# A change to a kernel

A Trainium2 kernel in Tile. Each change is traced through the code before it is run; then its result is given, and at the end why.

## The inputs

From the reference program:

~~~python
D_MODEL = 1024
BATCH = 1
SEQ = 1024
DEPTH = 1
D_CONV = D_MODEL
CONV_A_WIDTH = 31
D_RNN = 1536
N_RNN_HEADS = 16
RNN_HEAD_DIM = D_RNN // N_RNN_HEADS
CONV_B_WIDTH = 4
LRU_C = 8.0
D_FF = 4 * D_MODEL
EPS = 1e-6
SPLITS = (D_CONV, D_CONV, D_RNN, D_RNN, D_MODEL, D_MODEL)
D_IN = sum(SPLITS)
CHUNK = 64
GROUP_W = 512
N_GROUPS = 3
D_MIX = N_GROUPS * GROUP_W
H_A = 4
DH_A = GROUP_W // H_A
CONV_K = 4
POOL_WINDOWS = (2, 4, 8, 16)
N_POOL = len(POOL_WINDOWS)
DC_B = GROUP_W // N_POOL
H_C = 4
DH_C = GROUP_W // H_C
N_MEM = 256
_SIZES = (2 * GROUP_W, GROUP_W, GROUP_W, GROUP_W, 2 * H_A, GROUP_W, GROUP_W, GROUP_W, GROUP_W)
N_IN = sum(_SIZES)
_OFFS = tuple(int(v) for v in np.cumsum(_SIZES)[:-1])
_drawn_inputs = setup_inputs
def setup_inputs(seed=0):
    out = dict(first_inputs(seed))
    for name, value in second_inputs(seed + 1).items():
        if name != "x":
            out[name + "_2"] = value
    return out
def setup_inputs(seed=0):
    import zlib
    import numpy as np
    out = dict(_drawn_inputs(seed))
    spreads = {}
    factors = {'g_mix': 4.681,
     'conv_a_b': 3.622,
     'ln_g': 16.255,
     'ln_b': 26.858,
     'b_rg_a': 8.0,
     'b_rg_x': 8.0,
     'g_mlp': 3.041,
     'conv_b_2': 40.015,
     'mem_norm_g_2': 8.0,
     'mlstm_norm_g_2': 4.378,
     'pool_scale_2': 4.824}
    for name, (base, spread) in spreads.items():
        noise = np.random.default_rng([zlib.crc32(name.encode()), seed]).standard_normal(out[name].shape)
        drawn = base * np.exp(spread * noise) if base else spread * noise
        out[name] = __import__('jax').numpy.asarray(drawn.astype(out[name].dtype))
    for name, factor in factors.items():
        out[name] = (out[name] * factor).astype(out[name].dtype)
    return out
~~~

## The kernel

This version passes the check below.

~~~python
from contextlib import ExitStack
import numpy as np
import concourse.bass as bass
import concourse.tile as tile
from concourse import mybir
F32 = mybir.dt.float32
F32R = mybir.dt.float32r
AF = mybir.ActivationFunctionType
ALU = mybir.AluOpType
AX = mybir.AxisListType
P = 128
S = 1024
HALF = 512
D = 1024
EPS = 1e-6
KC = D // P
N_RNN = 16
HEAD = 96
N_MEM = 256
SCALE = 128.0 ** -0.5
V_COLS = (
    ("g_mix", 8), ("b_in", 56), ("conv_a_b", 8), ("ln_g", 8), ("ln_b", 8),
    ("conv_b_b", 12), ("b_rg_a", 16), ("b_rg_x", 16), ("lam", 16), ("g_mlp", 8),
    ("norm_g_2", 8), ("conv_b_2", 8), ("mlstm_norm_g_2", 4), ("pool_scale_2", 4),
    ("mem_norm_g_2", 8), ("g_final", 8), ("final_norm_g_2", 8), ("conv_a_w", 8 * 31), ("conv_b_w", 12 * 4), ("conv_w_2", 8 * 4),
    ("gate_b", 1), ("inv_count", 16),
)
V_OFF = {}
_o = 0
for _n, _c in V_COLS:
    V_OFF[_n] = _o
    _o += _c
V_TOTAL = _o
RNN_ORDER = np.concatenate([np.concatenate([np.arange(HEAD) + (4 * g + j) * HEAD, np.arange(32) + (4 * g + 3) * HEAD + 32 * j])
                            for g in range(4) for j in range(3)])
IN_ORDER = np.concatenate([np.arange(2048), 2048 + RNN_ORDER, 3584 + RNN_ORDER, np.arange(5120, 7168)])
class Act:
    def __init__(self, n):
        self.n = n
        self.h = {}
        self.l = {}
    def H(self, hf, k):
        return self.h[hf, k // 2][:, k % 2, :]
    def L(self, hf, k):
        return self.l[hf, k // 2][:, k % 2, :]
class Builder:
    def __init__(self, nc, tc, io, out):
        self.nc, self.tc, self.io, self.out = nc, tc, io, out
        self.n = 0
    def name(self, s):
        self.n += 1
        return f"{s}_{self.n}"
    def page(self, tag, dt=F32, shape=(P, S)):
        return self.pages.tile(list(shape), dt, tag=tag, name=self.name(tag))
    def roll(self, dt=F32, shape=(P, S)):
        return self.rolls.tile(list(shape), dt, tag="roll", name=self.name("roll"))
    def tmp(self, tag, dt=F32, shape=(P, HALF)):
        return self.tmps[tag].tile(list(shape), dt, tag=tag, name=self.name(tag))
    def load(self, src, tag="ld"):
        t = self.tmp(tag)
        self.nc.sync.dma_start(t, src)
        return t
    def small(self, shape=(P, 1), tag="small"):
        return self.smalls.tile(list(shape), F32, tag=tag, name=self.name(tag))
    def psum(self, shape=(P, HALF), tag="pm"):
        return self.psums[tag].tile(list(shape), F32, tag=tag, name=self.name(tag))
    def vec(self, name, i=0, n=1):
        o = V_OFF[name] + i
        return self.pv[:, o:o + n]
    def urgent(self):
        return self.tc.high_priority(offset=URGENT)
    def weight(self, src, cols=1024):
        nc = self.nc
        with self.tc.high_priority(offset=W_AHEAD):
            st = self.wst.tile([P, cols], F32, tag="wst", name=self.name("wst"))
            nc.sync.dma_start(st, src)
            h = self.wh.tile([P, cols], F32R, tag="wh", name=self.name("wh"))
            nc.scalar.activation(h, st, AF.Copy)
            l = self.wl.tile([P, cols], F32R, tag="wl", name=self.name("wl"))
            nc.vector.tensor_tensor(l, st, h.bitcast(F32), ALU.subtract)
        return h, l
    def mm3(self, ps, terms, ordered=False):
        n = len(terms) * 3
        i = 0
        if ordered:
            for aH, aL, bH, bL in terms:
                for a, b in ((aL, bH), (aH, bL), (aH, bH)):
                    self.nc.tensor.matmul(ps, a, b, start=i == 0, stop=i == n - 1)
                    i += 1
            return
        for aH, aL, bH, bL in terms:
            for a, b in ((aL, bH), (aH, bL)):
                self.nc.tensor.matmul(ps, a, b, start=i == 0, stop=i == n - 1)
                i += 1
        for aH, aL, bH, bL in terms:
            self.nc.tensor.matmul(ps, aH, bH, start=i == 0, stop=i == n - 1)
            i += 1
    def split(self, srcap, H, L):
        self.nc.scalar.activation(H, srcap, AF.Copy)
        self.nc.vector.tensor_tensor(L, srcap, H.bitcast(F32), ALU.subtract)
    def ct(self, w, act, hf, ordered=False):
        h, l = w
        ps = self.psum()
        self.mm3(ps, [(h[:, k * P:(k + 1) * P], l[:, k * P:(k + 1) * P], act.H(hf, k), act.L(hf, k))
                      for k in range(KC)], ordered)
        return ps
    def act_pages(self, act, hf, pr, tag):
        act.h[hf, pr] = self.page(f"{tag}h{hf}{pr}", F32R, (P, 2, HALF))
        act.l[hf, pr] = self.page(f"{tag}l{hf}{pr}", F32R, (P, 2, HALF))
    def ext_pages(self, act, hf, pr, e):
        act.h[hf, pr] = self.page(f"e{e}", F32R, (P, 2, HALF))
        act.l[hf, pr] = self.page(f"e{e + 2}", F32R, (P, 2, HALF))
    def square_sum(self, acc, x, scale=1.0, eng=None):
        nc = self.nc
        sq = self.tmp("row" if acc is None else "c", shape=(P, x.shape[-1]))
        nc.scalar.activation(sq, x, AF.Square, scale=scale)
        if acc is None:
            return sq
        (eng or nc.vector).tensor_tensor(acc, acc, sq, ALU.add)
        return acc
    def spread(self, acc, const):
        n = acc.shape[-1]
        h, l = self.tmp("c", F32R, (P, n)), self.tmp("c", F32R, (P, n))
        self.split(acc, h, l)
        ps = self.psum((P, n), "pa")
        self.nc.tensor.matmul(ps, const, l, start=True, stop=False)
        self.nc.tensor.matmul(ps, const, h, start=False, stop=True)
        return ps
    def rsqrt(self, v, eps, tag="c", out=None):
        nc, V = self.nc, self.nc.vector
        n = v.shape[-1]
        y, t = self.tmp(tag, shape=(P, n)), self.tmp(tag, shape=(P, n))
        if eps:
            nc.scalar.activation(y, v, AF.Ln, bias=self.epsc if eps == EPS else self.eps2c)
        else:
            nc.scalar.activation(y, v, AF.Ln)
        nc.scalar.activation(y, y, AF.Exp, scale=-0.5)
        if eps:
            V.scalar_tensor_tensor(t, v, eps, y, ALU.add, ALU.mult)
        else:
            V.tensor_tensor(t, v, y, ALU.mult)
        V.scalar_tensor_tensor(t, t, -0.5, y, ALU.mult, ALU.mult)
        out = y if out is None else out
        V.scalar_tensor_tensor(out, t, 1.5, y, ALU.add, ALU.mult)
        return out
    def scaled(self, act, hf, xs, g, rs, tag="act"):
        for k in range(KC):
            if k % 2 == 0:
                self.act_pages(act, hf, k // 2, tag)
            t = self.tmp("c")
            self.nc.vector.scalar_tensor_tensor(t, xs[k], g[:, k:k + 1], rs, ALU.mult, ALU.mult)
            self.split(t, act.H(hf, k), act.L(hf, k))
    def setup(self):
        nc = self.nc
        c = self.consts
        self.pv = c.tile([P, V_TOTAL], F32, name="pv")
        nc.sync.dma_start(self.pv, self.io["pv"])
        self.ident = c.tile([P, P], F32, name="ident")
        nc.gpsimd.memset(self.ident, 0.0)
        nc.gpsimd.affine_select(self.ident, self.ident, pattern=[[-1, P]], compare_op=ALU.not_equal, fill=1.0,
                                base=0, channel_multiplier=1)
        self.epsc = c.tile([P, 1], F32, name="epsc")
        nc.gpsimd.memset(self.epsc, EPS)
        self.eps2c = c.tile([P, 1], F32, name="eps2c")
        nc.gpsimd.memset(self.eps2c, EPS * EPS)
        ones = self.tmp("c", shape=(P, P))
        nc.gpsimd.memset(ones, 1.0)
        for n, f in (("mean_d", 1.0 / D), ("mean_h", 1.0 / P), ("ones_r", 1.0)):
            t = c.tile([P, P], F32R, name=n)
            nc.scalar.activation(t, ones, AF.Copy, scale=f)
            setattr(self, n, t)
        self.gg = c.tile([P, KC], F32, name="gg")
        nc.vector.tensor_tensor(self.gg, self.vec("g_final", 0, KC), self.vec("norm_g_2", 0, KC), ALU.mult)
    def softplus_lam(self):
        nc, V = self.nc, self.nc.vector
        lam = self.vec("lam", 0, N_RNN)
        c = self.consts
        def t(n):
            return c.tile([P, N_RNN], F32, name=n)
        ab, y, w, w2, acc, rec = t("sp_ab"), t("sp_y"), t("sp_w"), t("sp_w2"), t("sp_acc"), t("sp_rec")
        nc.scalar.activation(ab, lam, AF.Abs)
        nc.scalar.activation(y, ab, AF.Exp, scale=-1.0)
        V.tensor_scalar(rec, y, 2.0, None, ALU.add)
        V.reciprocal(rec, rec)
        V.tensor_tensor(w, y, rec, ALU.mult)
        V.tensor_tensor(w2, w, w, ALU.mult)
        V.tensor_scalar(acc, w2, 1.0 / 19.0, 1.0 / 17.0, ALU.mult, ALU.add)
        for k in range(7, 0, -1):
            V.tensor_tensor(acc, acc, w2, ALU.mult)
            V.tensor_scalar(acc, acc, 1.0 / (2 * k + 1), None, ALU.add)
        V.tensor_tensor(acc, acc, w2, ALU.mult)
        V.tensor_scalar(acc, acc, 1.0, None, ALU.add)
        V.tensor_tensor(acc, acc, w, ALU.mult)
        V.tensor_scalar(ab, lam, -1.0, 0.0, ALU.mult, ALU.max)
        V.scalar_tensor_tensor(acc, acc, 2.0, ab, ALU.mult, ALU.add)
        self.sp8 = t("sp8")
        V.tensor_scalar(self.sp8, acc, 8.0, None, ALU.mult)
        self.nsp8 = t("nsp8")
        V.tensor_scalar(self.nsp8, acc, -8.0, None, ALU.mult)
    def norm1(self):
        nc, V = self.nc, self.nc.vector
        self.h = Act(KC)
        self.raw = Act(KC)
        x = [self.page(f"x{k}") for k in range(KC)]
        g = self.vec("g_mix", 0, KC)
        self.a_first = {}
        rs = []
        for hf in range(2):
            sl = slice(hf * HALF, (hf + 1) * HALF)
            acc = None
            for k in range(KC):
                xk = x[k][:, sl]
                nc.sync.dma_start(xk, self.io["x"][k][:, sl])
                if k % 2 == 0:
                    th, tl = (f"e{k // 2}", f"e{4 + k // 2}") if hf == 0 else (f"acth1{k // 2}", f"actl1{k // 2}")
                    self.raw.h[hf, k // 2] = self.page(th, F32R, (P, 2, HALF))
                    self.raw.l[hf, k // 2] = self.page(tl, F32R, (P, 2, HALF))
                H, L = self.raw.H(hf, k), self.raw.L(hf, k)
                nc.scalar.activation(H, xk, AF.Copy, scale=g[:, k:k + 1])
                V.scalar_tensor_tensor(L, xk, g[:, k:k + 1], H.bitcast(F32), ALU.mult, ALU.subtract)
                acc = self.square_sum(acc, xk)
            t = self.tmp("row")
            self.rsqrt(self.spread(acc, self.mean_d), EPS, out=t)
            rs.append(t)
            self.branch_a_raw(hf, rs[hf])
            if hf == 0:
                self.scaled(self.h, 0, [t[:, sl] for t in x], g, rs[0])
        self.scaled(self.h, 1, [t[:, sl] for t in x], g, rs[1])
    def branch_a_raw(self, hf, rs):
        nc, V = self.nc, self.nc.vector
        sl = slice(hf * HALF, (hf + 1) * HALF)
        for c in range(2):
            if hf == 0:
                wv = self.weight(self.io["w_in"][c])
                wg = self.weight(self.io["w_in"][8 + c])
                self.a_first[c] = (wv, wg, self.roll())
            wv, wg, u = self.a_first[c]
            psg = self.ct(wg, self.raw, hf, c == 0 and hf == 0)
            sg = self.tmp("b")
            V.tensor_tensor(sg, psg, rs, ALU.mult)
            nc.scalar.activation(sg, sg, AF.Sigmoid, bias=self.vec("b_in", 8 + c))
            psv = self.ct(wv, self.raw, hf, c == 0 and hf == 0)
            t = self.tmp("b")
            V.tensor_tensor(t, psv, rs, ALU.mult)
            V.scalar_tensor_tensor(u[:, sl], t, self.vec("b_in", c), sg, ALU.add, ALU.mult)
    def branch_a_pair(self, c0):
        nc = self.nc
        us = [self.page(f"e{4 + c}") if c < 4 else self.roll() for c in (c0, c0 + 1)]
        ws = [(self.weight(self.io["w_in"][c]), self.weight(self.io["w_in"][8 + c])) for c in (c0, c0 + 1)]
        for hf in range(2):
            sl = slice(hf * HALF, (hf + 1) * HALF)
            for c, u, (wv, wg) in zip((c0, c0 + 1), us, ws):
                psg = self.ct(wg, self.h, hf)
                sg = self.tmp("b")
                nc.scalar.activation(sg, psg, AF.Sigmoid, bias=self.vec("b_in", 8 + c))
                psv = self.ct(wv, self.h, hf)
                nc.vector.scalar_tensor_tensor(u[:, sl], psv, self.vec("b_in", c), sg, ALU.add, ALU.mult)
        for c, u in zip((c0, c0 + 1), us):
            self.uc[c] = self.page(f"e{c}")
            self.conv_a(c, u, self.uc[c])
    def conv_a(self, c, u, uc):
        V = self.nc.vector
        def w(s):
            return self.vec("conv_a_w", c * 31 + 30 - s)
        step = CONV_STEP
        for s in range(31):
            with self.tc.high_priority(offset=-step * s):
                if s == 0:
                    self.nc.scalar.activation(uc, u, AF.Identity, scale=w(0), bias=self.vec("conv_a_b", c))
                else:
                    V.scalar_tensor_tensor(uc[:, s:], u[:, :S - s], w(s), uc[:, s:], ALU.mult, ALU.add)
    def branch_b_in(self, c, j, v_d):
        nc, V = self.nc, self.nc.vector
        w = self.weight(self.io["w_in"][16 + c])
        xb = self.page("x6")
        for hf in range(2):
            ps = self.ct(w, self.h, hf)
            nc.scalar.activation(xb[:, hf * HALF:(hf + 1) * HALF], ps, AF.Identity, bias=self.vec("b_in", 16 + c))
        v = self.page("x7")
        def wt(s):
            return self.vec("conv_b_w", c * 4 + 3 - s)
        nc.scalar.activation(v, xb, AF.Identity, scale=wt(0), bias=self.vec("conv_b_b", c))
        for s in range(1, 4):
            V.scalar_tensor_tensor(v[:, s:], xb[:, :S - s], wt(s), v[:, s:], ALU.mult, ALU.add)
        for hf in range(2):
            nc.sync.dma_start(v_d[hf][32 * j:32 * j + 32, :], v[HEAD:P, hf * HALF:(hf + 1) * HALF])
        vh = self.page(f"x{j}", F32R)
        vl = self.page(f"x{3 + j}", F32R)
        self.split(v, vh, vl)
        return vh, vl
    def branch_b(self, g, filler):
        nc, V, A, G = self.nc, self.nc.vector, self.nc.scalar, self.nc.gpsimd
        hv = (slice(0, HALF), slice(HALF, S))
        rows = slice(0, HEAD)
        v_d = [self.tmp("ld") for _ in range(2)]
        vs = [self.branch_b_in(3 * g + j, j, v_d) for j in range(3)]
        filler()
        w = self.weight(self.io["w_rg"][g])
        extra = []
        for hf in range(2):
            h, l = self.tmp("row", F32R), self.tmp("row", F32R)
            self.split(v_d[hf][rows, :], h[rows, :], l[rows, :])
            extra.append((h, l))
        gl_d = [self.tmp("c") for _ in range(2)]
        for n in range(4):
            hd = 4 * g + n
            src = [(vs[n][0][rows, sl], vs[n][1][rows, sl]) if n < 3 else (extra[hf][0][rows, :], extra[hf][1][rows, :])
                   for hf, sl in enumerate(hv)]
            gate, a, m, gl = [], [], [], []
            for hf in range(2):
                for i, bname in ((0, "b_rg_a"), (1, "b_rg_x")):
                    ps = self.psum(tag="pa")
                    o = slice((2 * n + i) * P, (2 * n + i + 1) * P)
                    self.mm3(ps, [(w[0][rows, o], w[1][rows, o], *src[hf])])
                    t = self.tmp("a")
                    A.activation(t[rows, :], ps[rows, :], AF.Sigmoid, bias=self.vec(bname, hd)[rows, :])
                    gate.append(t)
            for hf in range(2):
                t = self.tmp("a")
                A.activation(t[rows, :], gate[2 * hf][rows, :], AF.Exp, scale=self.nsp8[rows, hd:hd + 1])
                a.append(t)
            for hf in range(2):
                r = gate[2 * hf][rows, :]
                A.activation(r, r, AF.Tanh, scale=self.sp8[rows, hd:hd + 1])
            for hf in range(2):
                t = self.tmp("c")
                A.activation(t[rows, :], a[hf][rows, :], AF.Square)
                V.scalar_tensor_tensor(gate[2 * hf][rows, :], t[rows, :], 1.0, gate[2 * hf][rows, :], ALU.add, ALU.mult)
                m.append(gate[2 * hf])
            for hf in range(2):
                A.activation(m[hf][rows, :], m[hf][rows, :], AF.Sqrt)
            V.memset(m[0][rows, 0:1], 1.0)
            if n < 3:
                c = 3 * g + n
                wgb = self.weight(self.io["w_in"][28 + c])
                for hf in range(2):
                    psb = self.ct(wgb, self.h, hf)
                    t = self.tmp("b")
                    b = self.vec("b_in", 28 + c)
                    with self.urgent():
                        A.activation(t[rows, :], psb[rows, :], AF.Gelu_apprx_tanh, bias=b[rows, :])
                        A.activation(gl_d[hf][32 * n:32 * n + 32, :], psb[HEAD:P, :], AF.Gelu_apprx_tanh, bias=b[HEAD:P, :])
                    gl.append(t)
            else:
                gl = gl_d
            prev = None
            for hf in range(2):
                r, i_, gt = (self.tmp('c')[rows, :] if n < 3 else None), gate[2 * hf + 1][rows, :], gl[hf][rows, :]
                if n < 3:
                    G.tensor_tensor(r, src[hf][0].bitcast(F32), src[hf][1].bitcast(F32), ALU.add)
                else:
                    r = v_d[hf][rows, :]
                G.tensor_tensor(i_, i_, r, ALU.mult)
                V.tensor_tensor(i_, i_, m[hf][rows, :], ALU.mult)
                V.tensor_tensor_scan(i_, a[hf][rows, :], i_, 0.0 if prev is None else prev[:, HALF - 1:HALF], ALU.mult, ALU.add)
                prev = i_
                G.tensor_tensor(gt, gt, i_, ALU.mult)
                if n < 3:
                    nc.sync.dma_start(self.p_dram[3 * g + n][hf][0:HEAD, :], gt)
                else:
                    for j in range(3):
                        nc.sync.dma_start(self.p_dram[3 * g + j][hf][HEAD:P, :], gl[hf][32 * j:32 * j + 32, :])
    def sig_chunk(self, c, hfs=(0, 1), w=None):
        nc = self.nc
        w = w or self.weight(self.io["w_in"][40 + c])
        for hf in hfs:
            ps = self.ct(w, self.h, hf)
            t = self.tmp("b")
            nc.scalar.activation(t, ps, AF.Sigmoid, bias=self.vec("b_in", 40 + c))
            nc.sync.dma_start(self.sig_dram[c][hf], t)
        return w
    def ln_stats(self, hf):
        nc, V, A = self.nc, self.nc.vector, self.nc.scalar
        sl = slice(hf * HALF, (hf + 1) * HALF)
        acc = self.tmp("row")
        V.tensor_tensor(acc, self.uc[0][:, sl], self.uc[1][:, sl], ALU.add)
        for c in range(2, 8):
            V.tensor_tensor(acc, acc, self.uc[c][:, sl], ALU.add)
        pm = self.spread(acc, self.mean_d)
        acc = None
        for c in range(8):
            x = self.uc[c][:, sl]
            V.tensor_tensor(x, x, pm, ALU.subtract)
            acc = self.square_sum(acc, x)
        rstd = self.rsqrt(self.spread(acc, self.mean_d), EPS)
        for c in range(8):
            x = self.uc[c][:, sl]
            V.tensor_tensor(x, x, rstd, ALU.mult)
            A.activation(x, x, AF.Silu, scale=self.vec("ln_g", c), bias=self.vec("ln_b", c))
    def ln_apply(self, hf):
        sl = slice(hf * HALF, (hf + 1) * HALF)
        for c in range(8):
            if c % 2 == 0:
                self.act_pages(self.u, hf, c // 2, "act")
            self.split(self.uc[c][:, sl], self.u.H(hf, c), self.u.L(hf, c))
    def mixer_in(self):
        self.uc = {}
        n_s = (0, 2, 4, 8, 12)
        for r in range(4):
            if r == 0:
                for c in range(2):
                    self.uc[c] = self.page(f"e{c}")
                    self.conv_a(c, self.a_first[c][2], self.uc[c])
            if r < 3:
                self.branch_a_pair(2 * r + 2)
            sig = list(range(n_s[r], n_s[r + 1]))
            self.branch_b(r, lambda: [self.sig_chunk(c) for c in sig[:2]])
            for c in sig[2:]:
                self.sig_chunk(c)
        self.u = Act(KC)
        for hf in range(2):
            self.ln_stats(hf)
        ws = [self.sig_chunk(12 + i, (0,)) for i in range(4)]
        self.ln_apply(0)
        for i in range(4):
            self.sig_chunk(12 + i, (1,), ws[i])
        self.ln_apply(1)
    def load_split(self, act, hf, srcs, first, tag, ld="ld"):
        for i, src in enumerate(srcs):
            k = first + i
            if k % 2 == 0:
                if k < 8:
                    self.act_pages(act, hf, k // 2, tag)
                else:
                    self.ext_pages(act, hf, k // 2, hf * 4 + k // 2 - 4)
            t = self.load(src, ld)
            self.split(t, act.H(hf, k), act.L(hf, k))
    def mixer_out(self):
        nc, V, A = self.nc, self.nc.vector, self.nc.scalar
        m1 = [None] * 8
        ws = {}
        def ya(c, hf):
            if c not in ws:
                ws[c] = self.weight(self.io["w_a_out"][c])
            if m1[c] is None:
                m1[c] = self.page(f"x{c}")
            sg = self.load(self.sig_dram[c][hf])
            ps = self.ct(ws[c], self.u, hf)
            V.tensor_tensor(m1[c][:, hf * HALF:(hf + 1) * HALF], ps, sg, ALU.mult)
        for b in range(2):
            for hf in range(2):
                for c in range(4 * b, 4 * b + 4):
                    ya(c, hf)
        p = Act(12)
        mx = Act(8)
        for hf in range(2):
            self.load_p(p, hf)
        for pr in range(4):
            w0 = self.weight(self.io["w_b_out"][3 * pr])
            w1 = self.weight(self.io["w_b_out"][3 * pr + 1])
            w2 = self.weight(self.io["w_b_out"][3 * pr + 2])
            for hf in range(2):
                for j, w in ((0, w0), (1, w1)):
                    c = 2 * pr + j
                    sg = self.load(self.sig_dram[8 + c][hf])
                    ps = self.psum()
                    terms = [(w[0][:, k * P:(k + 1) * P], w[1][:, k * P:(k + 1) * P], p.H(hf, k), p.L(hf, k))
                             for k in range(8)]
                    o = j * 512
                    terms += [(w2[0][:, o + k * P:o + (k + 1) * P], w2[1][:, o + k * P:o + (k + 1) * P],
                               p.H(hf, 8 + k), p.L(hf, 8 + k)) for k in range(4)]
                    self.mm3(ps, terms)
                    t = self.tmp("b")
                    V.tensor_tensor(t, ps, sg, ALU.mult)
                    ms = m1[c][:, hf * HALF:(hf + 1) * HALF]
                    V.tensor_tensor(ms, ms, t, ALU.add)
        for hf in range(2):
            for c in range(8):
                if c % 2 == 0:
                    self.act_pages(mx, hf, c // 2, "act")
                self.split(m1[c][:, hf * HALF:(hf + 1) * HALF], mx.H(hf, c), mx.L(hf, c))
        return mx
    def load_p(self, p, hf):
        self.load_split(p, hf, [self.p_dram[c][hf] for c in range(12)], 0, "act", "a")
    def out_proj(self, mx):
        nc, V = self.nc, self.nc.vector
        self.x1 = [None] * 8
        h2 = Act(KC)
        acc = [None, None]
        for b in range(2):
            ws = [self.weight(self.io["w_o"][4 * b + i]) for i in range(4)]
            for hf in range(2):
                sl = slice(hf * HALF, (hf + 1) * HALF)
                for i in range(4):
                    c = 4 * b + i
                    if hf == 0:
                        self.x1[c] = self.page(f"x{c}")
                    xr = self.load(self.io["x"][c][:, sl])
                    ps = self.ct(ws[i], mx, hf)
                    V.tensor_tensor(self.x1[c][:, sl], ps, xr, ALU.add)
                    acc[hf] = self.square_sum(acc[hf], self.x1[c][:, sl])
                if b == 1:
                    rs = self.rsqrt(self.spread(acc[hf], self.mean_d), EPS)
                    self.scaled(h2, hf, [t[:, sl] for t in self.x1], self.vec("g_mlp", 0, KC), rs)
        return h2
    def ct4(self, w, j, act, hf, first=0, cols=slice(0, HALF)):
        ps = self.psum((P, cols.stop - cols.start))
        h, l = w
        self.mm3(ps, [(h[:, j * HALF + k * P:j * HALF + (k + 1) * P], l[:, j * HALF + k * P:j * HALF + (k + 1) * P],
                       act.H(hf, first + k)[:, cols], act.L(hf, first + k)[:, cols]) for k in range(4)])
        return ps
    def mlp(self, h2):
        nc, V, A = self.nc, self.nc.vector, self.nc.scalar
        h3 = Act(KC)
        for e in range(8):
            if e == 6:
                self.mem = self.mem_norm()
            f = Act(4)
            ws = [self.weight(self.io["w_1"][4 * e + i]) for i in range(4)]
            for hf in range(2):
                for pr in range(2):
                    self.ext_pages(f, hf, pr, hf * 4 + pr)
                for i in range(4):
                    ps = self.ct(ws[i], h2, hf, e == 0 and i == 0)
                    t = self.tmp("b")
                    with self.urgent():
                        A.activation(t, ps, AF.Relu)
                    t2 = self.tmp("b")
                    V.tensor_tensor(t2, t, t, ALU.mult)
                    self.split(t2, f.H(hf, i), f.L(hf, i))
            w2 = [self.weight(self.io["w_2"][4 * e + i]) for i in range(4)]
            for hf in range(2):
                sl = slice(hf * HALF, (hf + 1) * HALF)
                acc1 = acc2 = None
                for c in range(8):
                    ps = self.ct4(w2[c // 2], c % 2, f, hf)
                    x = self.x1[c][:, sl]
                    with self.urgent():
                        V.tensor_tensor(x, ps, x, ALU.add)
                    if e == 7:
                        acc1 = self.square_sum(acc1, x)
                        acc2 = self.square_sum(acc2, x, self.vec("g_final", c), nc.gpsimd)
                if e == 7:
                    V.scalar_tensor_tensor(acc2, acc1, EPS, acc2, ALU.mult, ALU.add)
                    rs = self.rsqrt(self.spread(acc2, self.mean_d), EPS * EPS)
                    self.scaled(h3, hf, [t[:, sl] for t in self.x1], self.gg, rs)
                    rs1 = self.rsqrt(self.spread(acc1, self.mean_d), EPS, out=acc1)
                    with self.tc.high_priority(offset=-LATE):
                        for c in range(8):
                            x = self.x1[c][:, sl]
                            V.scalar_tensor_tensor(x, x, self.vec("g_final", c), rs1, ALU.mult, ALU.mult)
                            nc.sync.dma_start(self.x_dram[c][hf], x)
        return h3
    def gates(self, h3):
        nc, V, A, G = self.nc, self.nc.vector, self.nc.scalar, self.nc.gpsimd
        w = self.weight(self.io["w_in_2"][32])
        gb = V_OFF["gate_b"]
        self.acol = self.consts.tile([P, 8, 4], F32, name="acol")
        last = None
        for hf in range(2):
            sl = slice(hf * HALF, (hf + 1) * HALF)
            ig, lf, y, u, z = [self.tmp("a", shape=(4, HALF)) for _ in range(5)]
            ps = self.ct(w, h3, hf)
            V.tensor_scalar(ig, ps[0:4, :], self.pv[0:4, gb:gb + 1], None, ALU.add)
            V.tensor_scalar(lf, ps[32:36, :], self.pv[32:36, gb:gb + 1], None, ALU.add)
            A.activation(y, lf, AF.Abs)
            A.activation(y, y, AF.Exp, scale=-1.0)
            V.tensor_scalar(u, y, 1.0, None, ALU.add)
            A.activation(z, u, AF.Ln)
            V.scalar_tensor_tensor(y, u, -1.0, y, ALU.add, ALU.subtract)
            A.activation(u, z, AF.Exp, scale=-1.0)
            V.tensor_tensor(u, u, y, ALU.mult)
            V.tensor_tensor(z, z, u, ALU.subtract)
            V.scalar_tensor_tensor(lf, lf, 0.0, z, ALU.min, ALU.subtract)
            V.tensor_tensor_scan(u, lf, lf, last[:, 0:1] if hf else 0.0, ALU.add, ALU.bypass)
            V.tensor_tensor(ig, ig, u, ALU.subtract)
            V.tensor_tensor_scan(y, ig, ig, last[:, 1:2] if hf else 0.0, ALU.max, ALU.max)
            if hf == 0:
                last = self.consts.tile([4, 2], F32, name="scan_last")
                V.tensor_copy(last[:, 0:1], u[:, HALF - 1:HALF])
                V.tensor_copy(last[:, 1:2], y[:, HALF - 1:HALF])
            nc.sync.dma_start(self.rows_dram[0][hf], y)
            V.tensor_tensor(u, u, y, ALU.add)
            A.activation(u, u, AF.Exp, scale=-1.0)
            nc.sync.dma_start(self.rows_dram[1][hf], u)
            pt = self.psum((P, 4, 4), "pa")
            for j in range(4):
                nc.tensor.transpose(pt[:, j, :], ig[:, j * P:(j + 1) * P], self.ident[:4, :4])
            V.tensor_copy(self.acol[:, hf * 4:hf * 4 + 4, :], pt)
    def qk_proj(self, h, h3, tags):
        nc, V, A = self.nc, self.nc.vector, self.nc.scalar
        qk = []
        for i, c in enumerate((h, 4 + h)):
            w = self.weight(self.io["w_in_2"][c])
            raw = self.page(tags[2 * i + 1])
            for hf in range(2):
                ps = self.ct(w, h3, hf)
                A.activation(raw[:, hf * HALF:(hf + 1) * HALF], ps, AF.Copy)
            cv = self.roll()
            def wt(s):
                return self.vec("conv_w_2", c * 4 + 3 - s)
            V.tensor_scalar(cv, raw, wt(0), self.vec("conv_b_2", c), ALU.mult, ALU.add)
            for s in range(1, 4):
                V.scalar_tensor_tensor(cv[:, s:], raw[:, :S - s], wt(s), cv[:, s:], ALU.mult, ALU.add)
            A.activation(cv, cv, AF.Silu)
            H = self.page(tags[2 * i], F32R)
            L = self.page(tags[2 * i + 1], F32R)
            self.split(cv, H, L)
            qk += [H, L]
        return qk
    def v_proj(self, hp, h3, tags):
        nc, V, A = self.nc, self.nc.vector, self.nc.scalar
        ws = [self.weight(self.io["w_v_2"][2 * hp + g]) for g in range(2)]
        vh = [self.page(t, F32R, (P, 4, 256)) for t in tags[:2]]
        vl = [self.page(t, F32R, (P, 4, 256)) for t in tags[2:]]
        for t2 in range(4):
            hf = t2 // 2
            ps = self.psum((P, 2, 256))
            for j in range(2):
                sl = slice((t2 % 2 * 2 + j) * P, (t2 % 2 * 2 + j + 1) * P)
                self.mm3(ps[:, j, :], [(h3.H(hf, k)[:, sl], h3.L(hf, k)[:, sl],
                                        ws[k // 4][0][:, (k % 4) * 256:(k % 4 + 1) * 256],
                                        ws[k // 4][1][:, (k % 4) * 256:(k % 4 + 1) * 256]) for k in range(KC)])
            o = slice(t2 % 2 * 2, t2 % 2 * 2 + 2)
            self.split(ps, vh[hf][:, o, :], vl[hf][:, o, :])
        def get(h, j):
            o = slice((h % 2) * P, (h % 2 + 1) * P)
            return vh[j // 4][:, j % 4, o], vl[j // 4][:, j % 4, o]
        return get
    def oz_proj(self, h, h3):
        A, V = self.nc.scalar, self.nc.vector
        wo = self.weight(self.io["w_in_2"][8 + h])
        wz = self.weight(self.io["w_in_2"][12 + h])
        r = []
        for hf in range(2):
            so = self.tmp("b")
            A.activation(so, self.ct(wo, h3, hf), AF.Sigmoid)
            sz = self.tmp("b")
            A.activation(sz, self.ct(wz, h3, hf), AF.Silu)
            r.append((so, sz))
        return r
    def mlstm_attn(self, h, qk, v, oz):
        nc, V, A, G = self.nc, self.nc.vector, self.nc.scalar, self.nc.gpsimd
        qH, qL, kH, kL = qk
        M = nc.tensor.matmul
        for hf in range(2):
            sl = slice(hf * HALF, (hf + 1) * HALF)
            so, sz = oz[hf]
            mb = self.tmp("row")
            nc.sync.dma_start(mb, self.rows_dram[0][hf][h:h + 1, :].partition_broadcast(P))
            num = self.psum(tag="pa")
            acc = None
            nt = 4 * hf + 4
            for j in range(nt):
                d0 = max(0, j * P - hf * HALF)
                n0 = min(d0, 256)
                tr = slice(hf * HALF + n0, (hf + 1) * HALF)
                ss = slice(j * P, (j + 1) * P)
                s = self.psum(tag="pa")
                self.mm3(s[:, n0:], [(kH[:, ss], kL[:, ss], qH[:, tr], qL[:, tr])])
                e = self.tmp("a")
                V.tensor_scalar(e[:, n0:], mb[:, n0:], self.acol[:, j, h:h + 1], 0.0, ALU.subtract, ALU.max)
                A.activation(e[:, n0:], e[:, n0:], AF.Exp, scale=-1.0)
                if j >= 4 * hf:
                    w = d0 + P - n0
                    G.affine_select(e[:, n0:n0 + w], e[:, n0:n0 + w], pattern=[[1, w]], compare_op=ALU.is_ge,
                                    fill=0.0, base=n0 - d0, channel_multiplier=-1)
                V.scalar_tensor_tensor(e[:, n0:], s[:, n0:], SCALE, e[:, n0:], ALU.mult, ALU.mult)
                pH = self.tmp("a", F32R)
                pL = self.tmp("a", F32R)
                self.split(e[:, n0:], pH[:, n0:], pL[:, n0:])
                if acc is None:
                    acc = e
                else:
                    G.tensor_tensor(acc[:, n0:], acc[:, n0:], e[:, n0:], ALU.add)
                vH, vL = v(h, j)
                M(num[:, n0:], vL, pH[:, n0:], start=j == 0, stop=False)
                M(num[:, n0:], vH, pL[:, n0:], start=False, stop=False)
                M(num[:, n0:], vH, pH[:, n0:], start=False, stop=j == nt - 1)
            em = self.tmp("row")
            nc.sync.dma_start(em, self.rows_dram[1][hf][h:h + 1, :].partition_broadcast(P))
            dd = em
            da = self.tmp("c")
            A.activation(da, self.spread(acc, self.ones_r), AF.Abs)
            V.tensor_tensor(dd, da, em, ALU.max)
            V.tensor_tensor(so, so, num, ALU.mult)
            pm = self.spread(self.square_sum(None, so), self.mean_h)
            V.scalar_tensor_tensor(dd, dd, EPS, dd, ALU.mult, ALU.mult)
            V.scalar_tensor_tensor(dd, dd, 1e38, pm, ALU.min, ALU.add)
            rs = self.rsqrt(dd, 0.0)
            V.scalar_tensor_tensor(so, so, self.vec("mlstm_norm_g_2", h), rs, ALU.mult, ALU.mult)
            V.tensor_tensor(so, so, sz, ALU.mult)
            nc.sync.dma_start(self.y_dram[h][hf], so)
    def pool_group(self, gi, h3, tags):
        nc, V, A = self.nc, self.nc.vector, self.nc.scalar
        win = 2 << gi
        w = self.weight(self.io["w_in_2"][16 + gi])
        wz = self.weight(self.io["w_in_2"][20 + gi])
        st = self.tmp("ld", shape=(P, P))
        nc.sync.dma_start(st, self.io["pool_w_2"][gi])
        wp = self.tmp("c", F32R, (P, 2, P))
        self.split(st, wp[:, 0, :], wp[:, 1, :])
        u = self.page(tags[0])
        for hf in range(2):
            ps = self.ct(w, h3, hf)
            A.activation(u[:, hf * HALF:(hf + 1) * HALF], ps, AF.Copy)
        bufs = [self.page(tags[1]), self.page(tags[2])]
        src = u
        for i in range(gi + 1):
            d = 1 << i
            dst = bufs[i % 2]
            V.tensor_copy(dst[:, :d], src[:, :d])
            V.tensor_tensor(dst[:, d:], src[:, d:], src[:, :S - d], ALU.add)
            src = dst
        pl = src
        V.tensor_tensor(pl[:, :win], src[:, :win], self.vec("inv_count", 0, win), ALU.mult)
        V.tensor_tensor(pl[:, :win], pl[:, :win], u[:, :win], ALU.subtract)
        V.scalar_tensor_tensor(pl[:, win:], src[:, win:], 1.0 / win, u[:, win:], ALU.mult, ALU.subtract)
        for hf in range(2):
            sl = slice(hf * HALF, (hf + 1) * HALF)
            pH = self.tmp("c", F32R)
            pL = self.tmp("c", F32R)
            self.split(pl[:, sl], pH, pL)
            psz = self.ct(wz, h3, hf)
            sz = self.tmp("b")
            A.activation(sz, psz, AF.Silu)
            ps = self.psum(tag="pa")
            self.mm3(ps, [(wp[:, 0, :], wp[:, 1, :], pH, pL)])
            V.scalar_tensor_tensor(sz, ps, self.vec("pool_scale_2", gi), sz, ALU.mult, ALU.mult)
            nc.sync.dma_start(self.y_dram[4 + gi][hf], sz)
    def mem_norm(self):
        nc, V = self.nc, self.nc.vector
        raw = []
        acc = None
        for i in range(4):
            r = self.tmp("c", shape=(P, 2, N_MEM))
            nc.sync.dma_start(r, self.io["mem_2"][i])
            raw.append(r)
            for j in range(2):
                acc = self.square_sum2(acc, r[:, j, :])
        rs = self.rsqrt(self.spread2(acc, self.mean_d), EPS, "a")
        mH = [self.roll(F32R, (P, 4, N_MEM)) for _ in range(2)]
        mL = [self.tmp("a", F32R, (P, 2, N_MEM)) for _ in range(4)]
        for k in range(KC):
            r = raw[k // 2][:, k % 2, :]
            V.scalar_tensor_tensor(r, r, self.vec("mem_norm_g_2", k), rs, ALU.mult, ALU.mult)
            self.split(r, mH[k // 4][:, k % 4, :], mL[k // 2][:, k % 2, :])
        return (lambda k: mH[k // 4][:, k % 4, :]), (lambda k: mL[k // 2][:, k % 2, :])
    def square_sum2(self, acc, x):
        sq = self.tmp("row" if acc is None else "a", shape=(P, N_MEM))
        self.nc.scalar.activation(sq, x, AF.Square)
        if acc is None:
            return sq
        self.nc.vector.tensor_tensor(acc, acc, sq, ALU.add)
        return acc
    def spread2(self, acc, const):
        h, l = self.tmp("a", F32R, (P, N_MEM)), self.tmp("a", F32R, (P, N_MEM))
        self.split(acc, h, l)
        ps = self.psum((P, N_MEM), "pa")
        self.nc.tensor.matmul(ps, const, l, start=True, stop=False)
        self.nc.tensor.matmul(ps, const, h, start=False, stop=True)
        return ps
    def mem_kv(self, mH, mL, kv_tags):
        km = [self.page(t, F32R, (P, 4, N_MEM)) for t in kv_tags[:2]]
        vm = [self.page(t, F32R, (P, 2, HALF)) for t in kv_tags[2:]]
        for h in range(4):
            w = self.weight(self.io["w_kv_k"][h])
            ps = self.psum((P, N_MEM))
            self.mm3(ps, [(w[0][:, k * P:(k + 1) * P], w[1][:, k * P:(k + 1) * P], mH(k), mL(k)) for k in range(KC)])
            self.split(ps, km[0][:, h, :], km[1][:, h, :])
        wv = [self.weight(self.io["w_kv_v"][g]) for g in range(4)]
        for t in range(2):
            ps = self.psum()
            sl = slice(t * P, (t + 1) * P)
            self.mm3(ps, [(mH(k)[:, sl], mL(k)[:, sl],
                           wv[k // 2][0][:, (k % 2) * HALF:(k % 2 + 1) * HALF],
                           wv[k // 2][1][:, (k % 2) * HALF:(k % 2 + 1) * HALF]) for k in range(KC)])
            self.split(ps, vm[0][:, t, :], vm[1][:, t, :])
        self.km, self.vm = km, vm
    def attn_proj(self, h, h3, tags):
        A, V = self.nc.scalar, self.nc.vector
        w = self.weight(self.io["w_in_2"][24 + h])
        wz = self.weight(self.io["w_in_2"][28 + h])
        qH, qL = self.page(tags[0], F32R), self.page(tags[1], F32R)
        sz = []
        for hf in range(2):
            sl = slice(hf * HALF, (hf + 1) * HALF)
            self.split(self.ct(w, h3, hf), qH[:, sl], qL[:, sl])
            z = self.tmp("b")
            A.activation(z, self.ct(wz, h3, hf), AF.Silu)
            sz.append(z)
        return qH, qL, sz
    def attn_head(self, h, pr):
        nc, V, A = self.nc, self.nc.vector, self.nc.scalar
        qH, qL, sz = pr
        for hf in range(2):
            pt = [self.psum(tag="pa") for _ in range(2)]
            for j2 in range(2):
                s = self.psum((P, 2, N_MEM), "pa")
                for j in range(2):
                    o = hf * HALF + (j2 * 2 + j) * P
                    sl = slice(o, o + P)
                    self.mm3(s[:, j, :], [(qH[:, sl], qL[:, sl], self.km[0][:, h, :], self.km[1][:, h, :])])
                mx = self.small((P, 2), "small2")
                V.tensor_reduce(mx, s, AX.X, ALU.max)
                V.tensor_scalar(mx, mx, -SCALE, None, ALU.mult)
                e = self.tmp("a", shape=(P, 2, N_MEM))
                sm = self.small((P, 2), "small2")
                for j in range(2):
                    A.activation(e[:, j, :], s[:, j, :], AF.Exp, bias=mx[:, j:j + 1], scale=SCALE, accum_out=sm[:, j:j + 1])
                V.reciprocal(sm, sm)
                for j in range(2):
                    V.tensor_scalar(e[:, j, :], e[:, j, :], sm[:, j:j + 1], None, ALU.mult)
                    for m in range(2):
                        o = (j2 * 2 + j) * P
                        nc.tensor.transpose(pt[m][:, o:o + P], e[:, j, m * P:(m + 1) * P], self.ident)
            terms = []
            for m in range(2):
                pH, pL = self.tmp("a", F32R), self.tmp("a", F32R)
                self.split(pt[m], pH, pL)
                hs = slice(h * P, (h + 1) * P)
                terms.append((self.vm[0][:, m, hs], self.vm[1][:, m, hs], pH, pL))
            ps = self.psum(tag="pa")
            self.mm3(ps, terms)
            V.tensor_tensor(sz[hf], ps, sz[hf], ALU.mult)
            nc.sync.dma_start(self.y_dram[8 + h][hf], sz[hf])
    def block2(self, h3, mem):
        E = [f"e{i}" for i in range(8)]
        X = [f"x{i}" for i in range(8)]
        cp, qk, v, oz = {}, {}, {}, {}
        for step in BLOCK2:
            kind, i = step[:-1], int(step[-1])
            if kind == "kv":
                self.mem_kv(*mem, E[0:4])
            elif kind == "gates":
                self.gates(h3)
            elif kind == "proj":
                cp[i] = self.attn_proj(i, h3, E[4 + i % 2 * 2:6 + i % 2 * 2])
            elif kind == "mem":
                self.attn_head(i, cp.pop(i))
            elif kind == "v":
                v[i] = self.v_proj(i, h3, (X[4:8], E[0:4])[i])
            elif kind == "qk":
                qk[i] = self.qk_proj(i, h3, (X[0:4], E[4:8])[i % 2])
            elif kind == "oz":
                oz[i] = self.oz_proj(i, h3)
            elif kind == "lstm":
                self.mlstm_attn(i, qk.pop(i), v[i // 2], oz.pop(i))
            else:
                self.pool_group(i, h3, [X[j] for j in POOL_PAGES[i]])
    def final(self):
        nc, V, G, A = self.nc, self.nc.vector, self.nc.gpsimd, self.nc.scalar
        x = [None] * 8
        ya = [Act(8), Act(8)]
        order = (2, 1, 0)
        for i, grp in enumerate(order):
            a, first = ya[i // 2], i % 2 * 4
            for hf in range(2):
                self.load_split(a, hf, [self.y_dram[4 * grp + c][hf] for c in range(4)], first, "act")
        for i, grp in enumerate(order):
            a, first = ya[i // 2], i % 2 * 4
            ws = [self.weight(self.io["w_out_2"][grp * 4 + j]) for j in range(4)]
            pieces = ((0, 0, HALF), (1, 0, HALF)) if i < 2 else ((0, 0, HALF), (1, 0, 256), (1, 256, HALF))
            prev = None
            for hf, c0, c1 in pieces:
                sl = slice(hf * HALF + c0, hf * HALF + c1)
                acc = None
                for c in range(8):
                    if i == 0:
                        if hf == 0:
                            x[c] = self.page(f"x{c}")
                        nc.sync.dma_start(x[c][:, sl], self.x_dram[c][hf])
                    ps = self.ct4(ws[c // 2], c % 2, a, hf, first, slice(c0, c1))
                    xs = x[c][:, sl]
                    V.tensor_tensor(xs, ps, xs, ALU.add)
                    if i == 2:
                        acc = self.square_sum(acc, xs)
                        if prev and c >= SHIFT:
                            self.finish(x, c - SHIFT, *prev)
                if i == 2:
                    if prev:
                        for c in range(8 - SHIFT, 8):
                            self.finish(x, c, *prev)
                    last = hf == 1 and c1 == HALF
                    for c in range(8 - N_POOL_END if last else 8, 8):
                        A.activation(x[c][:, sl], x[c][:, sl], AF.Copy, scale=self.vec("final_norm_g_2", c))
                    rs = self.tmp("row", shape=(P, c1 - c0))
                    self.rsqrt(self.spread(acc, self.mean_d), EPS, out=rs)
                    prev = (sl, rs, last)
        for c in range(8):
            self.finish(x, c, *prev)
    def finish(self, x, c, sl, rs, last):
        nc = self.nc
        xs = x[c][:, sl]
        if last and c >= 8 - N_POOL_END:
            nc.gpsimd.tensor_tensor(xs, xs, rs, ALU.mult)
        else:
            nc.vector.scalar_tensor_tensor(xs, xs, self.vec("final_norm_g_2", c), rs, ALU.mult, ALU.mult)
        nc.sync.dma_start(self.out[c][:, sl], xs)
    def build(self):
        tc = self.tc
        MT = bass.MemoryType
        with (
            tc.tile_pool(name="consts", bufs=1) as self.consts,
            tc.tile_pool(name="smalls", bufs=8) as self.smalls,
            tc.tile_pool(name="wst", bufs=2) as self.wst,
            tc.tile_pool(name="wh", bufs=N_W) as self.wh,
            tc.tile_pool(name="wl", bufs=N_W) as self.wl,
            tc.tile_pool(name="pages", bufs=1) as self.pages,
            tc.tile_pool(name="rolls", bufs=N_ROLL) as self.rolls,
            ExitStack() as stack,
            tc.tile_pool(name="dram", bufs=1, space=MT.DRAM) as dram,
        ):
            self.tmps = {t: stack.enter_context(tc.tile_pool(name="tmp_" + t, bufs=n)) for t, n in N_TMP.items()}
            self.psums = {t: stack.enter_context(tc.tile_pool(name=t, bufs=n, space=MT.PSUM)) for t, n in N_PS.items()}
            def dt(n, i, shape):
                return dram.tile(list(shape), F32, tag=f"{n}{i}", name=f"{n}{i}")
            self.p_dram = [[dt("p", 2 * c + hf, (P, HALF)) for hf in range(2)] for c in range(12)]
            self.sig_dram = [[dt("sig", 2 * c + hf, (P, HALF)) for hf in range(2)] for c in range(16)]
            self.y_dram = [[dt("y", 2 * c + hf, (P, HALF)) for hf in range(2)] for c in range(12)]
            self.x_dram = [[dt("xd", 2 * c + hf, (P, HALF)) for hf in range(2)] for c in range(8)]
            self.rows_dram = [[dt("rows", 2 * i + hf, (4, HALF)) for hf in range(2)] for i in range(2)]
            self.setup()
            self.norm1()
            self.softplus_lam()
            self.mixer_in()
            mx = self.mixer_out()
            h2 = self.out_proj(mx)
            h3 = self.mlp(h2)
            self.block2(h3, self.mem)
            self.final()
W_AHEAD = 200
LATE = 400
URGENT = 300
CONV_STEP = 30
N_ROLL = 2
N_TMP = {"a": 6, "b": 4, "c": 5, "ld": 2, "row": 3}
N_PS = {"pm": 4, "pa": 4}
N_W = 4
BLOCK2 = ("kv0", "proj0", "proj1", "gates0", "mem0", "v0", "proj2", "mem1", "qk0", "proj3", "mem2", "oz0", "mem3",
          "lstm0", "qk1", "oz1", "lstm1", "v1", "qk2", "oz2", "lstm2", "qk3", "pool0", "pool1", "pool2", "pool3", "oz3", "lstm3")
POOL_PAGES = ((4, 5, 6), (6, 7, 4), (4, 5, 6), (0, 1, 2))
N_POOL_END = 3
SHIFT = 2
def _ct(w):
    k, c = w.shape
    return w.reshape(k // P, P, c // P, P).transpose(2, 1, 0, 3).reshape(c // P, P, k)
def _tc(w):
    k, c = w.shape
    return w.reshape(k // 256, 2, P, c // HALF, HALF).transpose(3, 0, 2, 1, 4).reshape(-1, P, 1024)
def _ct_groups(w):
    k, c = w.shape
    return w.reshape(k // HALF, 4, P, c // 256, 2, P).transpose(0, 3, 2, 4, 1, 5).reshape(-1, P, 1024)
def _layout(a):
    o = {}
    o["x"] = a["x"].reshape(S, D).T.reshape(KC, P, S)
    o["w_in"] = _ct(a["w_in"][0][:, IN_ORDER])
    o["w_a_out"] = _ct(a["w_a_out"][0])
    wb = a["w_b_out"][0][RNN_ORDER].reshape(12, P, 4, 2, P)
    units = []
    for pr in range(4):
        for j in range(2):
            units.append(wb[:8, :, pr, j, :].transpose(1, 0, 2).reshape(P, 1024))
        units.append(wb[8:, :, pr, :, :].transpose(1, 2, 0, 3).reshape(P, 1024))
    o["w_b_out"] = np.stack(units)
    wr = np.zeros((4, P, 4, 2, P), np.float32)
    for i, n in enumerate(("w_rg_a", "w_rg_x")):
        wr[:, :HEAD, :, i, :HEAD] = a[n][0].reshape(4, 4, HEAD, HEAD).transpose(0, 2, 1, 3)
    o["w_rg"] = wr.reshape(4, P, 1024)
    o["w_o"] = _ct(a["w_o"][0])
    o["w_1"] = _ct(a["w_1"][0])
    o["w_2"] = _ct_groups(a["w_2"][0])
    w2 = a["w_in_2"][0]
    gates = np.zeros((D, P), np.float32)
    gates[:, 0:4] = w2[:, 2560:2564]
    gates[:, 32:36] = w2[:, 2564:2568]
    o["w_in_2"] = _ct(np.concatenate([w2[:, :1024], w2[:, 1536:2560], w2[:, 2568:], gates], axis=1))
    o["w_v_2"] = w2[:, 1024:1536].reshape(2, 4, P, 2, 256).transpose(3, 0, 2, 1, 4).reshape(4, P, 1024)
    o["mem_2"] = a["mem_2"].reshape(N_MEM, 4, 2, P).transpose(1, 3, 2, 0)
    o["w_kv_k"] = _ct(a["w_mem_kv_2"][0][:, :HALF])
    o["w_kv_v"] = _tc(a["w_mem_kv_2"][0][:, HALF:])
    o["pool_w_2"] = a["pool_w_2"][0]
    o["w_out_2"] = _ct_groups(a["w_out_2"][0])
    pv = np.zeros((P, V_TOTAL), np.float32)
    for n, c in V_COLS:
        off = V_OFF[n]
        if n == "gate_b":
            pv[0:4, off] = a["b_gates_2"][0, :4]
            pv[32:36, off] = a["b_gates_2"][0, 4:]
        elif n == "inv_count":
            pv[:, off:off + c] = (np.float32(1.0) / np.arange(1, c + 1, dtype=np.float32))[None, :]
        elif n in ("conv_a_w", "conv_b_w", "conv_w_2"):
            w = a[n][0][:, RNN_ORDER] if n == "conv_b_w" else a[n][0]
            kw, ch = w.shape
            pv[:, off:off + c] = w.reshape(kw, ch // P, P).transpose(2, 1, 0).reshape(P, c)
        elif n in ("b_rg_a", "b_rg_x", "lam"):
            pv[:HEAD, off:off + c] = a[n].reshape(c, HEAD).T
        else:
            v = a[n].reshape(-1)
            v = v[IN_ORDER] if n == "b_in" else v[RNN_ORDER] if n == "conv_b_b" else v
            pv[:, off:off + c] = v.reshape(c, P).T
    o["pv"] = pv
    return {k: np.ascontiguousarray(v) for k, v in o.items()}
def trace(nc, arrays):
    io = {n: nc.dram_tensor(f"in_{n}", v.shape, F32, kind="ExternalInput").ap() for n, v in arrays.items()}
    out = nc.dram_tensor("out_0_dram", (KC, P, S), F32, kind="ExternalOutput").ap()
    with tile.TileContext(nc) as tc:
        Builder(nc, tc, io, out).build()
def kernel(**inputs):
    import concourse.bacc as bacc
    from concourse.bass_utils import run_bass_kernel_spmd
    nc = bacc.Bacc("TRN2", target_bir_lowering=False, num_devices=1, dynamic_dma_scratch_size=1024)
    arrays = _layout({n: np.asarray(v) for n, v in inputs.items()})
    trace(nc, arrays)
    r = run_bass_kernel_spmd(nc, [{f"in_{n}": v for n, v in arrays.items()}], core_ids=[0])
    return np.ascontiguousarray(np.asarray(r.results[0]["out_0_dram"]).reshape(D, S).T).reshape(1, S, D)
~~~

## The check

Each version is built for the chip and then run in the instruction-level simulator with its race detector on. The run must end, and the outputs must be finite and agree with the reference within bounds. A version can fail by a data race, a semaphore race, a deadlock, NaN or inf, wrong values, a read of memory that it has not written, or a refusal by the build. The simulator fills memory that was never written with NaN and refuses most reads of bytes that still belong to an earlier tile. Tile gives a tile its slot at its first write; tiles of one tag take their slots in the order in which the code first writes them, while other ready work may be reordered; a deadlock over slots is found when the kernel is built.

## Change 1, to the kernel above

~~~diff
--- before.py
+++ after.py
@@ -924,7 +924,7 @@
 URGENT = 300
 CONV_STEP = 30
 N_ROLL = 2
-N_TMP = {"a": 6, "b": 4, "c": 5, "ld": 2, "row": 3}
+N_TMP = {"a": 7, "b": 4, "c": 5, "ld": 1, "row": 3}
 N_PS = {"pm": 4, "pa": 4}
 N_W = 4
 BLOCK2 = ("kv0", "proj0", "proj1", "gates0", "mem0", "v0", "proj2", "mem1", "qk0", "proj3", "mem2", "oz0", "mem3",
~~~

### Trace

1. One hunk, `N_TMP`: pool `tmp_a` (tag "a") goes from 6 to 7 slots, pool `tmp_ld` (tag "ld") from 2 to 1. No instruction, index, PSUM pool or shape changes.

2. Space. The largest "a" tile is `(P, HALF)` or `(P, 2, N_MEM)` in 4-byte elements, 2048 bytes a partition. The largest "ld" tile is `(P, HALF)` fp32, also 2048 bytes. One slot is added and one removed, so the SBUF total stays the same.

3. Tag "a" with 7 slots. Every allocation that found a slot among 6 finds one among 7. `load_p` passes `"a"` as `ld`, so the `p_dram` loads use this pool and not "ld". An extra slot adds no wait.

4. Users of tag "ld": `self.load` by default (in `ya`, the `w_b_out` loop, `out_proj`, `load_split` from `final`), `st` in `pool_group`, and `v_d = [self.tmp("ld") for _ in range(2)]` in `branch_b`. For each, the question is whether two "ld" tiles must be live together.

5. `load_split` in `final`: `t = self.load(src, ld)` is read only by `self.split(t, act.H(hf, k), act.L(hf, k))`, and the next load follows in the code. Trips k = 0 to 7 merely run in series on the single slot. `pool_group`: `st` is read only by `self.split(st, wp[:, 0, :], wp[:, 1, :])`, so it is released early.

6. `ya`, the `w_b_out` loop and `out_proj`: `sg` or `xr` is loaded and read once, by `V.tensor_tensor(..., ps, sg, ALU.mult)` or `V.tensor_tensor(self.x1[c][:, sl], ps, xr, ALU.add)`, before the next `self.load` is traced. That reader needs no later "ld" tile, so one slot serves these loops.

7. `branch_b(0)`, first writes. `branch_b_in(0, 0, v_d)` ends its convolution with `for hf in range(2): nc.sync.dma_start(v_d[hf][32 * j:32 * j + 32, :], v[HEAD:P, hf * HALF:(hf + 1) * HALF])`. At j = 0, hf = 0, `v_d[0]` partitions 0 to 31 are written, and `v_d[0]` takes the only slot. At j = 0, hf = 1, the DMA is the first write of `v_d[1]`, which needs a slot and must wait for the release of `v_d[0]`.

8. What the release of `v_d[0]` needs: all its accessors. These are the writes at j = 1 (partitions 32 to 63) and j = 2 (64 to 95), `self.split(v_d[0][rows, :], ...)` into `extra[0]`, and at n = 3, hf = 0, `r = v_d[hf][rows, :]` followed by `G.tensor_tensor(i_, i_, r, ALU.mult)`.

9. Can those run while the `v_d[1]` DMA at j = 0 is held? Tile may reorder ready work, so queue order alone does not settle it; the data and slot dependences do. The held DMA reads `v`, made by `v = self.page("x7")`, and `pages` has `bufs=1`, so tag "x7" has one slot. The `v` of j = 0 is released only after every reader, the held DMA among them.

10. At j = 1, `v = self.page("x7")` is a new tile whose first write, `nc.scalar.activation(v, xb, AF.Identity, scale=wt(0), ...)`, needs the "x7" slot. The j = 1 write into `v_d[0][32:64, :]` reads this new `v`.

11. The cycle: the write of `v_d[1][0:32]` waits for the "ld" slot; that slot waits for the write of `v_d[0][32:64]`; that write waits for `v` of j = 1; that tile waits for the "x7" slot; that slot waits for the write of `v_d[1][0:32]`. Each edge is a data dependence or a one-slot tag, so no ordering of ready work breaks it. With 2 slots the first edge is absent, because both `v_d` tiles are placed at j = 0.

12. The groups g = 1, 2, 3 of `mixer_in` hold the same pair of tiles and the same cycle. Nothing before `branch_b(0)` uses "ld": `norm1` loads straight into `x[k]`, and `sig_chunk` uses "b".

13. Other faults. The seventh "a" slot and the single "ld" slot change no access pattern or value, and Tile orders slot reuse by releases, so no race or stale read arises from steps 3, 5 and 6.

14. Weighing. The space sum is unchanged and the short-lived "ld" users only serialise. The slot cycle of step 11 is certain on every schedule and lies in `branch_b(0)`. A deadlock over slots is found when the kernel is built, so the forecast is a deadlock reported at build, before any simulation.

Verdict before the run: it deadlocks (chance of passing: 2 in 100).

### Result

The version deadlocked.

~~~text
DeadlockException: Deadlock detected!
Tile ld_147_1101 (needed by I-1167, InstDMACopy from kernel.py::286) is waiting for a slot of tag 'ld' of pool 'tmp_ld' (bufs=1); all of that tag's slots are held by ld_146_1100.
Tile x7_163_1231 (needed by I-1232, InstActivation from kernel.py::282) is waiting for a slot of tag 'x7' of pool 'pages' (bufs=1); all of that tag's slots are held by x7_154_1161.
Tile x6_169_1248 (needed by I-1274, InstActivation from kernel.py::278) is waiting for a slot of tag 'x6' of pool 'pages' (bufs=1); all of that tag's slots are held by x6_160_1178.
Tile wh_285_1872 (needed by I-1873, InstActivation from kernel.py::78) is waiting for a slot of tag 'wh' of pool 'wh' (bufs=4); all of that tag's slots are held by wh_190_1438, wh_276_1854, wh_279_1860, wh_282_1866.
Tile wst_312_2224 (needed by I-2225, InstDMACopy from kernel.py::76) is waiting for a slot of tag 'wst' of pool 'wst' (bufs=2); all of that tag's slots are held by wst_284_1870, wst_303_2154.
Tile b_288_1901 (needed by I-1902, InstActivation from kernel.py::255) is waiting for a slot of tag 'b' of pool 'tmp_b' (bufs=4); all of that tag's slots are held by b_235_1637, b_237_1665, b_256_1752, b_258_1780.
If the tiles on a line above must be live at the same time, raise bufs= for their tag or give some of them another tag.
  line 1004, in kernel: trace(nc, arrays)
  line 997, in trace: with tile.TileContext(nc) as tc:
~~~

## Trying a fix

Step 11 found this cycle: `ld_147_1101` is `v_d[1]`, kept out by `v_d[0]` (`ld_146_1100`), and `x7_163_1231` is the next `v`, blocked by `x7_154_1161`. One `v_d` tile needs another tag; the added "a" slot is the place.

~~~diff
--- before.py
+++ after.py
@@ -293,5 +293,5 @@
         hv = (slice(0, HALF), slice(HALF, S))
         rows = slice(0, HEAD)
-        v_d = [self.tmp("ld") for _ in range(2)]
+        v_d = [self.tmp("ld"), self.tmp("a")]
         vs = [self.branch_b_in(3 * g + j, j, v_d) for j in range(3)]
         filler()
~~~

`v_d[0]` and `v_d[1]` no longer share a slot, so the copies at j = 0 can both start. In `branch_b` each head holds four `gate` and two `a` tiles; with `v_d[1]` that makes seven, exactly the pool, so the old six remain. SBUF space is unchanged. The risk is a slot cycle through the full "a" pool, but earlier groups never wait for later ones, so it weighs little. Chance of passing: 91 in 100.

The patched version passed the check.

The pass confirms that moving `v_d[1]` to tag "a" cures the fault, and that one "ld" slot serves every remaining user in the simulator; the patched version was not run on a chip. Both counts of the change stay. It gives up the seventh "a" slot as a spare for the heads while `v_d[1]` is live. Giving `v_d[0]` the "a" tag instead is the mirror-image place, not run.

## Why change 1 failed

The rule comes from the check and from Tile's releases: a tile gets its slot at its first write, and a slot is freed only after all accessors of its holder. Two tiles filled in turns, as `v_d` is, therefore need two slots when the source of the next turn itself waits for the held write. Before the change, `"ld": 2` placed both `v_d` tiles at j = 0.

On a chip. The build stops while the instructions are being ordered, so no program exists and nothing reaches a chip.

The trace in hindsight. Step 11 decided it, built on steps 7 to 10, and the message names its two waits first. The slot sizes of 2048 bytes and the partition ranges 0 to 31, 32 to 63 and 64 to 95 recount correctly. The build of the failing version stopped at the cycle, so steps 5 and 6, on single-slot "ld" use in `final`, `pool_group`, `mixer_out` and `out_proj`, were not tested by that run. The patched version keeps `"ld": 1` and passed, so they hold. No second fault showed.

To carry over. When a change lowers the slot count of a tag, list each place where a tile of that tag is still in use when the next one is first written, as `v_d[0]` is. Where too few slots are left, check whether releasing the earlier tile depends on the first write of the later one, directly or through another tag whose slots are all held.
